# A change to a kernel

A Trainium2 kernel in raw Bass. Each change is traced through the code before it is run; then its result is given, and at the end why.

## The inputs

From the reference program:

~~~python
D_MODEL = 1024
BATCH = 1
SEQ = 256
DEPTH = 2
GRID_W = 64
CTX_LEN = 256
HEAD_DIM = 64
MLA_HEADS = D_MODEL // (2 * HEAD_DIM)
MLA_Q_RANK = 3 * D_MODEL // 8
MLA_KV_RANK = D_MODEL // 4
MLA_NOPE = HEAD_DIM
MLA_ROPE = HEAD_DIM // 2
MLA_QK = MLA_NOPE + MLA_ROPE
MLA_V = HEAD_DIM
NA_HEADS = D_MODEL // (2 * HEAD_DIM)
NA_WIN_ROWS = 8
NA_WIN_COLS = 16
D_IN = MLA_Q_RANK + MLA_KV_RANK + MLA_ROPE + 3 * NA_HEADS * HEAD_DIM
ROPE_THETA = 10000.0
Q_BLOCK = 128
CONV_WIDTH = 31
PEER_HEADS = 8
PEER_N_KEYS = 128
PEER_N_EXPERTS = PEER_N_KEYS * PEER_N_KEYS
PEER_TOPK = 16
PEER_KEY_DIM = 256
PEER_TOKEN_BLOCK = 128
EPS = 1e-6
CHUNK = 64
RMS_EPS = 1e-6
D_FF = 2816
DA_HEADS = 4
DA_HEAD_DIM = 64
DA_V_DIM = 2 * DA_HEAD_DIM
DA_WIDTH = DA_HEADS * DA_V_DIM
ML_HEADS = 4
ML_QK_DIM = 64
ML_V_DIM = 128
ML_WIDTH = ML_HEADS * ML_V_DIM
ML_CONV = 4
ML_QK_COLS = 2 * ML_HEADS * ML_QK_DIM
MIX_WIDTH = DA_WIDTH + ML_WIDTH
SPLIT_IDX = tuple(int(s) for s in np.cumsum(COLS)[:-1])
def setup_inputs(seed=0):
    out = dict(first_inputs(seed))
    for name, value in second_inputs(seed + 1).items():
        if name != "x":
            out[name + "_2"] = value
    return out
def setup_inputs(seed=0):
    import zlib
    import numpy as np
    out = dict(_drawn_inputs(seed))
    spreads = {}
    factors = {'g_norm1': 2.741,
     'mla_g_qa': 8.0,
     'mla_g_kva': 4.627,
     'mla_g_q': 8.0,
     'mla_g_k': 8.0,
     'na_g_q': 8.0,
     'na_g_k': 8.0,
     'na_rpb': 6.724,
     'conv_b_pw1': 18.234,
     'conv_b_ln': 8.297,
     'ml_conv_b_2': 7.95,
     'g_norm2': 3.027,
     'conv_b_dw': 8.0,
     'conv_g_ln': 2.979,
     'conv_b_pw2': 3.104}
    for name, (base, spread) in spreads.items():
        noise = np.random.default_rng([zlib.crc32(name.encode()), seed]).standard_normal(out[name].shape)
        drawn = base * np.exp(spread * noise) if base else spread * noise
        out[name] = jnp.asarray(drawn.astype(out[name].dtype))
    for name, factor in factors.items():
        out[name] = (out[name] * factor).astype(out[name].dtype)
    return out
~~~

## The kernel

This version passes the check below. Parts that the changes do not touch are left out, as marked.

~~~python
import itertools
import math
from collections import namedtuple
from contextlib import ExitStack
import numpy as np
import concourse.bass as bass
from concourse import mybir
F32 = mybir.dt.float32
F32R = mybir.dt.float32r
U32 = mybir.dt.uint32
ALU = mybir.AluOpType
ACT = mybir.ActivationFunctionType
AX_X = mybir.AxisListType.X
P = 128
D = 1024
KC = D // P
# ... lines 17 to 40 left out
HALF = D // 2
# ... lines 42 to 48 left out
PICKS = H * TB * TOPK
# ... lines 50 to 63 left out
ARENA_PAIRS = 10
PAIR_RING = ARENA_PAIRS + 4
# ... lines 66 to 188 left out
        before, plan.bank_set = plan.bank_set, banks
# ... lines 190 to 310 left out
def bass_two_blocks(nc, stream, mod_rows_in, c_rows, x_cols, ctx_cols, cols_in, const_in, tab_attn, tab_mix, rpb_windows, keys_in, gain_rows,
# ... lines 312 to 315 left out
    with ExitStack() as ctx:
# ... lines 317 to 320 left out
        weights = sb("weights", [P, SLOTS, D])
# ... lines 322 to 324 left out
        w_hi = sb("w_hi", [P, 2, D], F32R)
        w_lo = sb("w_lo", [P, 2, D], F32R)
# ... lines 327 to 335 left out
        mod_rows = sb("mod_rows", [P, 4, HALF])
        rstd = sb("rstd", [P, 2, T])
        small = sb("small", [P, 256])
        arena = sb("arena", [P, T * NKEY])
        ps = ctx.enter_context(nc.psum_tensor("ps", [P, 8, 512], F32))
        h_tok = h_res[:, :, :].rearrange("p c t -> p (c t)").rearrange("p (b n) -> p b n", b=TB)
        x_tok = sq[:, :].rearrange("p (b n) -> p b n", b=TB)
        row_root = sb("row_root", [P, 4, TB])
        stat = sb("stat", [P, 3, 32])
        raw_max, neg_max, row_sum = stat[:, 0], stat[:, 1], stat[:, 2]
        da_stat = small[:, 0:8 * AHEAD].rearrange("p (b n) -> p b n", b=AHEAD)
        def bank(pr):
            return ps[:, pr.bank, :]
        def y_tok(b):
            return ps[:, 2 * b:2 * b + 2, :].rearrange("p b n -> p (b n)")
        def col(name, k=0, n=1, rows=slice(0, P)):
            return cols[rows, COL[name][0] + k:COL[name][0] + k + n]
        def const(name, rows=slice(0, P), a=0, b=None):
            first, n = CON[name]
            return con[rows, first + a:first + (n if b is None else b)]
        def carve(sizes):
            at, got = 0, {}
            for name, n in sizes:
                got[name] = arena[:, at:at + n]
                at += n
            assert at <= T * NKEY, at
            return got
        A = carve([("a2", KC * S2), ("ctx", KC * T), ("cq", 3 * T), ("ckv", 2 * S2), ("kr", S2),
                   ("qn", 4 * T), ("kn", 4 * S2), ("vn", 4 * S2), ("qm", H * T), ("km", H * S2), ("vm", 4 * S2),
                   ("tab", 2 * T + TB * T), ("nb", TB * H * T), ("oT", KC * T), ("pt", 2 * 4 * T), ("spare", D)])
        mod_flat = mod_rows[:, :, :].rearrange("p q n -> p (q n)")
        a2 = A["a2"].rearrange("p (c t) -> p c t", c=KC)
        ctx_t = A["ctx"].rearrange("p (c t) -> p c t", c=KC)
        cq = A["cq"].rearrange("p (c t) -> p c t", c=3)
        ckv = A["ckv"].rearrange("p (c t) -> p c t", c=2)
        kr = A["kr"]
        qn = A["qn"].rearrange("p (c t) -> p c t", c=4)
        kn = A["kn"].rearrange("p (c t) -> p c t", c=4)
        vn = A["vn"].rearrange("p (b n) -> p b n", b=4)
        qm = A["qm"].rearrange("p (h t) -> p h t", h=H)
        km = A["km"].rearrange("p (h t) -> p h t", h=H)
        vm = A["vm"].rearrange("p (b n) -> p b n", b=4)
        cos_m, sin_m = A["tab"][:, 0:T], A["tab"][:, T:2 * T]
        na_mask = A["tab"][:, 2 * T:].rearrange("p (b k) -> p b k", b=TB)
        nb = A["nb"].rearrange("p (b r h k) -> p b r h k", b=TB, r=T // GRID_W, h=H)
        oT = A["oT"].rearrange("p (c t) -> p c t", c=KC)
        hn_buf = [sq[:, :], sq[:, :], sq[:, :], A["a2"][:, 0:KC * T], sq[:, :]]
        probs = A["a2"][:, 0:AHEAD * S2].rearrange("p (b k) -> p b k", b=AHEAD)
        shifted = A["a2"][:, AHEAD * S2:2 * AHEAD * S2].rearrange("p (b k) -> p b k", b=AHEAD)
        rope_tmp = A["ctx"][:, 0:S2]
        kv_rstd = A["ctx"][:, S2:2 * S2]
        p_turn = [A[name][:, 4 * T * e:4 * T * (e + 1)].rearrange("p (k t) -> p k t", k=4)
                  for name in ("ctx", "pt") for e in range(2)]
        R = carve([("keys", 2 * H * NKEY), ("hb", TB * D), ("q", LEAD * 2 * T), ("s", LEAD * TB * 2 * NKEY),
                   ("s2", TB * 2 * NKEY), ("tv", 64), ("ti", 64), ("tf", 64), ("cand", TB * 256), ("cand2", TB * 256),
                   ("bv", 32), ("bp", 32), ("ab", 128), ("eq", TB * 256), ("res", 64), ("inv", 1), ("idx", PICKS),
                   ("gate", PICKS), ("raw", PICKS), ("act", PICKS), ("w", PICKS), ("diag", DIAGS * P),
                   ("uv", ARENA_PAIRS * 2 * D)])
        sub_keys = R["keys"].rearrange("p (m n) -> p m n", m=2 * H)
        h_rows = R["hb"].rearrange("p (b n) -> p b n", b=TB)
        pq = R["q"].rearrange("p (r e t) -> p r e t", r=LEAD, e=2)
        score = R["s"].rearrange("p (r b e k) -> p r b e k", r=LEAD, b=TB, e=2)
        score2 = R["s2"].rearrange("p (b e k) -> p b e k", b=TB, e=2)
        top_v = R["tv"].rearrange("p (b e k) -> p b e k", b=TB, e=2)
        top_i = R["ti"].bitcast(U32).rearrange("p (b e k) -> p b e k", b=TB, e=2)
        top_f = R["tf"].rearrange("p (b e k) -> p b e k", b=TB, e=2)
        cand = R["cand"].rearrange("p (b k) -> p b k", b=TB)
        cand2 = R["cand2"].rearrange("p (b k) -> p b k", b=TB)
        best = R["bv"].rearrange("p (b k) -> p b k", b=TB)
        best_p = R["bp"].bitcast(U32).rearrange("p (b k) -> p b k", b=TB)
        ab_u = R["ab"][:, 0:64].bitcast(U32).rearrange("p (e n) -> p e n", e=2)
        ab_f = R["ab"][:, 64:128].rearrange("p (e b k) -> p e b k", e=2, b=TB)
        eq = R["eq"].rearrange("p (b k a) -> p b k a", b=TB, k=TOPK)
        pick = R["res"].rearrange("p (e b k) -> p e b k", e=2, b=TB)
        expert = R["idx"].bitcast(U32)
        gate, act_raw, act_out, act_w = R["gate"], R["raw"], R["act"], R["w"]
        diag = R["diag"].rearrange("p (r n) -> p r n", r=DIAGS)
        arena_pairs = R["uv"].rearrange("p (r n) -> p r n", r=ARENA_PAIRS)
        split_pairs = [w_hi[:, :, :].rearrange("p r n -> p (r n)"), w_lo[:, :, :].rearrange("p r n -> p (r n)"),
                       a_hi[:, :, :].rearrange("p c t -> p (c t)"), a_lo[:, :, :].rearrange("p c t -> p (c t)")]
# ... lines 416 to 421 stand in the diff
            return pair[:, 0:D], pair[:, D:2 * D]
        y_rows = sq[:, :].rearrange("p (b n) -> p b n", b=2 * TB)
        act_ring = sq[:, 0:2 * T].rearrange("p (b t) -> p b t", b=2)
        v_full = sq[:, 2 * T:4 * T].rearrange("p (b t) -> p b t", b=2)
        PAD = T + TAPS - 1
        V = carve([("diags", EARLY_TAPS * P), ("pad", KC * PAD), ("acc", KC * T), ("sg", 4 * T), ("tmp", 2 * T), ("rows", 3 * D)])
        padded = V["pad"].rearrange("p (c t) -> p c t", c=KC)
        tap_diags = [R[name][:, P * k:P * (k + 1)] for name, n in (("keys", EARLY_TAPS), ("uv", TAP_ROWS * KC)) for k in range(n)]
        assert len(tap_diags) >= TAPS * len(TAPPED)
        acc = V["acc"].rearrange("p (c t) -> p c t", c=KC)
        sig = V["sg"].rearrange("p (b t) -> p b t", b=4)
        pw_tmp = V["tmp"].rearrange("p (b t) -> p b t", b=2)
        M = carve([("z", 16 * T), ("vd", TB * 512), ("vl", TB * 512), ("tab", 6 * T), ("rt", 2 * 2 * T),
                   ("sh", AHEAD * 2 * T), ("pr", AHEAD * 2 * T), ("dif", AHEAD * T), ("pt", 2 * 2 * T), ("y", KC * T),
                   ("cv", 4 * T), ("g", 10 * T), ("ut", 8), ("arg", 4 * T), ("e", 4 * T), ("w", 4 * T),
                   ("emn", 2 * T), ("den", 2 * T)])
        z = M["z"].rearrange("p (c t) -> p c t", c=16)
        vd = M["vd"].rearrange("p (b n) -> p b n", b=TB)
        vl = M["vl"].rearrange("p (b n) -> p b n", b=TB)
        cos_d, sin_d = M["tab"][:, 0:T], M["tab"][:, T:2 * T]
        da_mask = M["tab"][:, 2 * T:4 * T].rearrange("p (b k) -> p b k", b=TB)
        causal = M["tab"][:, 4 * T:6 * T].rearrange("p (b k) -> p b k", b=TB)
        da_rt = M["rt"].rearrange("p (b c t) -> p b c t", b=2, c=2)
        da_sh = M["sh"].rearrange("p (b c t) -> p b c t", b=AHEAD, c=2)
        da_pr = M["pr"].rearrange("p (b c t) -> p b c t", b=AHEAD, c=2)
        da_dif = M["dif"].rearrange("p (b t) -> p b t", b=AHEAD)
        da_turn = M["pt"].rearrange("p (b k t) -> p b k t", b=2, k=TB)
        gains_post = arena[:, T * NKEY - len(BLOCKS) * D:].rearrange("p (s n) -> p s n", n=D)
        y_t = M["y"].rearrange("p (c t) -> p c t", c=KC)
        conv = M["cv"].rearrange("p (c t) -> p c t", c=4)
        grow = M["g"].rearrange("p (c t) -> p c t", c=10)
        u_t = M["ut"].rearrange("p (b h) -> p b h", b=TB)
        ml_arg = M["arg"].rearrange("p (b s t) -> p b s t", b=2, s=TB)
        ml_e = M["e"].rearrange("p (b s t) -> p b s t", b=2, s=TB)
        ml_w = M["w"].rearrange("p (b s t) -> p b s t", b=2, s=TB)
        ml_emn = M["emn"].rearrange("p (b t) -> p b t", b=2)
        ml_den = M["den"].rearrange("p (b t) -> p b t", b=2)
        heads = [(P, A["qn"], NOPE, "na_g_q"), (P, A["kn"], NOPE, "na_g_k"), (QK, A["qm"][0:QK, :], QK, "g_q"),
                 (QK, A["km"][0:QK, 0:4 * S2], QK, "g_k"), (QK, A["km"][0:QK, 4 * S2:8 * S2], QK, "g_k")]
        halves = lambda a: [a[:, 0:D], a[:, D:2 * D]]
        c_row = mod_flat[:, 0:D]
        row_ring = halves(A["oT"]) + halves(A["pt"]) + [A["spare"], mod_flat[:, D:2 * D], A["ctx"][:, D:2 * D]]
        late_rows = [V["rows"][:, D * k:D * (k + 1)] for k in range(3)] + \
            [R["uv"][:, D * (TAP_ROWS + k):D * (TAP_ROWS + k + 1)] for k in range(LATE_ROWS - 3)]
        mod_at = [(l, m) for l, first, end in ADA_PARTS[1:] for m in range(4 * first, 4 * end)]
        W_BASE, F_BASE = {}, {}
        for f in range(2 * LAYERS):
            F_BASE[f] = FF_TILES * f
            W_BASE["ffn", f] = FF_TILES * f
        SPLIT_BASE, PART_BASE = {}, {}
        for f in range(2 * LAYERS):
            key = ("ffn", f)
            SPLIT_BASE[key], PART_BASE[key] = 3 * FF_TILES * f, 5 * FF_TILES * f
        A_BASE = {key: KC * place for place, key in enumerate(BLOCKS)}
        PARTS = {key: 5 * FF_TILES for key in PART_BASE}
        slot_loaded = [sem(f"slot_loaded{s}") for s in range(SLOTS)]
        tile_done = [sem(f"tile_done{s}") for s in range(SLOTS)]
        hi_ready = sem("hi_ready")
        lo_first = sem("lo_first")
        part_used = sem("part_used")
        mix_hi = sem("mix_hi")
        mix_lo_first = sem("mix_lo_first")
        mix_used = sem("mix_used")
        a_hi_ready = sem("a_hi_ready")
        a_lo_ready = sem("a_lo_ready")
        bank_ready = [sem(f"bank_ready{b}") for b in range(BANKS)]
        bank_taken = [sem(f"bank_taken{b}") for b in range(BANKS)]
        x_loaded = sem("x_loaded")
        ctx_loaded = sem("ctx_loaded")
        consts_loaded = sem("consts_loaded")
        cols_first = sem("cols_first")
        cond_zero = sem("cond_zero")
        bias_loaded = sem("bias_loaded")
        table_loaded = sem("table_loaded")
        dve_order = sem("dve_order")
        cond_ready = sem("cond_ready")
        mod_turned = sem("mod_turned")
        c_row_loaded = sem("c_row_loaded")
        c_row_ready = sem("c_row_ready")
        row_landed = [sem(f"row_landed{r}") for r in range(ROW_RING)]
# ... lines 502 to 526 left out
        assert all(k % PAIR_RING < ARENA_PAIRS for k in range(TURNED, PICKS))
        pair_landed = [sem(f"pair_landed{r}") for r in range(PAIR_RING)]
        dot_done = sem("dot_done")
# ... lines 530 to 591 left out
        def landed(l, pick_no):
            before = l * len(range(pick_no % PAIR_RING, PICKS, PAIR_RING))
            return 16 * (before + pick_no // PAIR_RING + 1)
# ... lines 595 to 597 left out
        squared = {"peer0": sq[:, :], "late0": sq[:, :], "conv": R["uv"][:, (TAP_ROWS - 2) * D:TAP_ROWS * D],
# ... lines 599 to 660 left out
        def _(pool):
# ... lines 662 to 689 left out
            def peer(l):
                base = PICKS * l
                for k in range(PICKS):
                    if k % TOPK == 0:
                        pool.wait_ge(expert_ready, CHOICES * l + k // TOPK + 1)
                    if base + k >= PAIR_RING:
                        pool.wait_ge(v_used, base + k - PAIR_RING + 1)
# ... lines 697 to 699 left out
                    rounded = k % PAIR_RING >= ARENA_PAIRS
                    pool.indirect_dma_start(
                        out=pair_of(k), out_offset=None, in_=experts[l].bitcast(F32R) if rounded else experts[l],
                        in_offset=bass.IndirectOffsetOnAxis(ap=expert[:, k:k + 1], axis=0)) \
                        .then_inc(pair_landed[k % PAIR_RING], 16)
# ... lines 705 to 712 left out
        def _(act):
# ... lines 714 to 755 left out
            def root(pr, key):
                inverse_root(pr, rstd[:, NORMS[key] % 2, norm_cols.get(key, slice(0, T))], D)
# ... lines 758 to 780 left out
            def pre_row(s, b):
# ... lines 782 to 785 left out
                row_root_of(2 * s, b, old_rows(s, b), 1.0 / D, "eps")
            def scale_last(s):
                act.wait_ge(rows_rooted, TB * (2 * s + 1))
                act.activation(scaled_rows(s)[:, 1, HALF:D], old_rows(s, 1)[:, HALF:D], ACT.Copy,
                               scale=row_root[:, 2, 1:2]).then_inc(scaled_second, 1)
            def post_rows(s, done, count, halved):
                scale, eps = (4.0 / D, "eps4") if halved else (1.0 / D, "eps")
# ... lines 793 to 923 left out
            def peer(l):
                pl = PL["peer", l]
                key = f"peer{l}"
                base = PICKS * l
# ... lines 928 to 942 left out
                def first_head(b, products, pr):
# ... lines 944 to 946 left out
                    for half, row in enumerate(pl["rows"][2 * b:2 * b + 2]):
                        copy_product(row, h_rows[:, b, HALF * half:HALF * (half + 1)], bank(row))
# ... lines 949 to 952 left out
                def gelu(first, end):
                    act.wait_ge(dot_done, base + end)
                    act.activation(act_out[:, first:end], act_raw[:, first:end], ACT.Gelu).then_inc(gelu_done, 1)
                def diagonals(n):
                    act.wait_ge(weighed, WEIGHED * l + n + 1)
                    for k in range(SPAN * n, SPAN * (n + 1)):
                        if base + k >= DIAGS:
                            act.wait_ge(v_used, base + k - DIAGS + 1)
# ... lines 961 to 984 left out
                act.wait_ge(v_used, base + PICKS - TOPK)
                for half in range(2):
                    act.activation(y_rows[:, half, :], ps[:, half, :], ACT.Copy).then_inc(y_copied, 1)
            def conv_phase():
# ... lines 989 to 1013 left out
                inverse_root(pl["var"], rstd[:, 0, :], D)
# ... lines 1015 to 1019 left out
            def ffn(f):
# ... lines 1021 to 1039 left out
                base = PART_BASE["ffn", f]
# ... lines 1041 to 1044 left out
                def part(i, n):
                    return lambda: act.wait_ge(part_used, i * 20 + (base + n))
# ... lines 1047 to 1068 left out
                post_rows(s, part_used, base + PARTS["ffn", f], True)
# ... lines 1070 to 1202 left out
        def _(pe):
# ... lines 1204 to 1466 left out
            def peer(l):
                pl = PL["peer", l]
                base = PICKS * l
# ... lines 1470 to 1483 left out
                def values(n):
                    b = n % PER_HEAD // PER_CHOICE
                    for k in range(SPAN * n, SPAN * (n + 1)):
                        pe.wait_ge(diag_ready, TURNED * l + k + 1)
                        pe.wait_ge(pair_landed[k % PAIR_RING], landed(l, k))
# ... lines 1489 to 1574 left out
            def ffn(f):
                pl = PL["ffn", f]
                s = BLOCKS.index(("ffn", f))
                base = W_BASE["ffn", f]
# ... lines 1579 to 1591 left out
                def second(q, i, o, start=False):
                    pe.wait_ge(w_ready, i * 4 + (base + q + 1))
# ... lines 1594 to 1606 left out
                pe.wait_ge(w_ready, 5 * 4 + (base + 2))
# ... lines 1608 to 1737 left out
        def _(dve):
# ... lines 1739 to 1956 left out
                        row_max(i + SOFTMAX_AHEAD)
                for m, pr in enumerate(pl["out"]):
                    wait_product(dve, pr)
                    x = h_res[:, m, block_cols[0]]
                    taken(dve.scalar_tensor_tensor(out=x, in0=bank(pr)[:, 0:P], scalar=mod[:, 0, 16 + m, 0:1],
                                                   in1=x, op0=ALU.mult, op1=ALU.add), pr)
                wait_taken(dve, pl["out"][7])
            def peer(l):
                pl = PL["peer", l]
                base = PICKS * l
                def normed(key, pr, b):
                    apply_norm(key, pr, lambda c: h_res[:, c, block_cols[b]], lambda c: gain[:, (2, 4)[l], c:c + 1],
                               lambda c: a_in[:, c, block_cols[b]], scaled_ready)
                def late_add(m):
                    pr = pl["late"][m // 4]
                    x, y = h_res[:, m, block_cols[1]], bank(pr)[:, P * (m % 4):P * (m % 4 + 1)]
                    if m % 4 == 0:
                        wait_product(dve, pr)
                    if l == 0:
                        dve.scalar_tensor_tensor(out=x, in0=y, scalar=mod[:, 0, 16 + m, 0:1], in1=x, op0=ALU.mult,
                                                 op1=ALU.add).then_inc(late_added, 1)
                    else:
                        tmp = pw_tmp[:, m % 2, 0:P]
                        link(dve.tensor_scalar(tmp, y, col("b_pw2", m), mod[:, 1, 16 + m, 0:1], ALU.add, ALU.mult))
                        dve.tensor_tensor(x, x, tmp, ALU.add).then_inc(late_added, 1)
                    if m % 4 == 3:
                        dve.wait_ge(late_added, KC * l + m + 1)
                        dve.sem_inc(bank_taken[pr.bank], 1)
                normed(f"peer{l}", pl["norm"], 0)
                def top16(rows):
                    for values, scratch, top, index in rows:
                        ins = dve.max(top[:, 0:8], values)
                    link(ins)
                    for values, scratch, top, index in rows:
                        dve.max_index(index[:, 0:8], top[:, 0:8], values)
                    for values, scratch, top, index in rows:
                        ins = dve.match_replace(scratch, top[:, 0:8], values, LOWEST)
                    link(ins)
                    for values, scratch, top, index in rows:
                        ins = dve.max(top[:, 8:16], scratch)
                    link(ins)
                    for values, scratch, top, index in rows:
                        ins = dve.max_index(index[:, 8:16], top[:, 8:16], scratch)
                    link(ins)
                def choose(c):
                    h, b = c // TB, c % TB
                    wait_taken(dve, pl["keys"][h] if c else pl["lead_keys"])
                    top16([(score[:, h % LEAD, b, e, :], score2[:, b, e, :], top_v[:, b, e, :], top_i[:, b, e, :])
                           for e in range(2)])
                    dve.tensor_copy(top_f[:, b], top_i[:, b])
                    link(dve.tensor_tensor(cand[:, b].rearrange("p (i j) -> p i j", i=TOPK),
                                           top_v[:, b, 0, :].unsqueeze(2).to_broadcast([P, TOPK, TOPK]),
                                           top_v[:, b, 1, :].unsqueeze(1).to_broadcast([P, TOPK, TOPK]), ALU.add))
                    top16([(cand[:, b, :], cand2[:, b, :], best[:, b, :], best_p[:, b, :])])
                    part = gate[:, TOPK * c:TOPK * (c + 1)]
                    dve.tensor_tensor(part, best[:, b], best[:, b, 0:1].to_broadcast([P, TOPK]),
                                      ALU.subtract).then_inc(logits_ready, 1)
                    places = ab_u.rearrange("p e (b k) -> p e b k", b=TB)
                    dve.tensor_scalar(places[:, 0, b], best_p[:, b], 4, None, ALU.logical_shift_right)
                    link(dve.tensor_scalar(places[:, 1, b], best_p[:, b], 15, None, ALU.bitwise_and))
                    link(dve.tensor_copy(ab_f[:, :, b], places[:, :, b]))
                    for e in range(2):
                        link(dve.tensor_tensor(eq[:, b], const("iota", a=0, b=TOPK).unsqueeze(1)
                                               .to_broadcast([P, TOPK, TOPK]),
                                               ab_f[:, e, b].unsqueeze(2).to_broadcast([P, TOPK, TOPK]),
                                               ALU.is_equal))
                        link(dve.tensor_tensor(eq[:, b], eq[:, b], top_f[:, b, e, :].unsqueeze(1)
                                               .to_broadcast([P, TOPK, TOPK]), ALU.mult))
                        link(dve.reduce_sum(pick[:, e, b], eq[:, b], AX_X))
                    dve.scalar_tensor_tensor(out=expert[:, TOPK * c:TOPK * (c + 1)], in0=pick[:, 0, b],
                                             scalar=float(NKEY), in1=pick[:, 1, b], op0=ALU.mult,
                                             op1=ALU.add).then_inc(expert_ready, 1)
                def settle(c):
                    part = gate[:, TOPK * c:TOPK * (c + 1)]
                    dve.wait_ge(gate_exp, CHOICES * l + c + 1)
                    link(dve.reduce_sum(R["inv"], part, AX_X))
                    link(dve.reciprocal(R["inv"], R["inv"]))
                    link(dve.tensor_tensor(part, part, R["inv"].to_broadcast([P, TOPK]), ALU.mult))
                def dots(n, first, end):
                    b = n % PER_HEAD // PER_CHOICE
# ... lines 2037 to 2043 stand in the diff
                        slice(TURNED + n - GROUPS, TURNED + n - GROUPS + 1)
                    dve.wait_ge(gelu_done, WEIGHED * l + n + 1)
                    dve.tensor_tensor(act_w[:, part], act_out[:, part], gate[:, part], ALU.mult).then_inc(weighed, 1)
                def add_row(k):
                    row, w = rows_of_pair(k)[1], act_w[:, k:k + 1]
                    dve.wait_ge(weighed, WEIGHED * l + GROUPS + k - TURNED + 1)
                    if k == TURNED:
                        link(dve.tensor_scalar(row, row, w, None, ALU.mult))
                    else:
                        link(dve.scalar_tensor_tensor(out=row, in0=row, scalar=w, in1=rows_of_pair(k - 1)[1],
                                                      op0=ALU.mult, op1=ALU.add))
                choose(0)
                for m in range(KC):
                    late_add(m)
                normed(f"late{l}", pl["late_norm"], 1)
                for n in range(GROUPS):
                    if n % PER_CHOICE == 0 and n < TB * PER_CHOICE:
                        wait_taken(dve, pl["rows"][2 * n // PER_CHOICE + 1])
                    dots(n, SPAN * n, SPAN * n + 1)
                    if n:
                        weigh(n - 1)
                    dots(n, SPAN * n + 1, SPAN * (n + 1))
                    if n % PER_CHOICE == 0:
                        settle(n // PER_CHOICE)
                    if n in CHOOSE_AT:
                        choose(CHOOSE_AT[n])
                dots(GROUPS, TURNED, TURNED + 1)
                weigh(GROUPS - 1)
                for k in range(TURNED, PICKS):
                    if k + 1 < PICKS:
                        dots(GROUPS, k + 1, k + 2)
                    weigh(GROUPS + k - TURNED)
                    add_row(k)
                    if k == TURNED and l == 0:
                        ada_rows(2)
                dve.wait_ge(v_used, base + TURNED)
                for half in range(2):
                    dve.tensor_tensor(y_rows[:, 2 + half, :], ps[:, 2 + half, :],
                                      rows_of_pair(PICKS - 1)[1][:, HALF * half:HALF * (half + 1)], ALU.add) \
                        .then_inc(y_copied, 1)
                dve.wait_ge(y_copied, 2 * TB * (l + 1))
                dve.sem_inc(v_used, LAST)
                for j, pr in enumerate(pl["back"]):
                    wait_product(dve, pr)
                    for i in range(2):
                        c = 2 * j + i
                        ins = dve.scalar_tensor_tensor(out=h_res[:, c, :], in0=bank(pr)[:, T * i:T * (i + 1)],
                                                       scalar=mod[:, l, 40 + c, 0:1], in1=h_res[:, c, :],
                                                       op0=ALU.mult, op1=ALU.add)
                    taken(ins, pr)
                if l < LAYERS - 1:
                    wait_taken(dve, pl["back"][3])
            def conv_phase():
                pl = PL["conv"]
                half = TAPS // 2
                dve.memset(padded[:, :, 0:half], 0.0)
                dve.memset(padded[:, :, half + T:PAD], 0.0)
                apply_norm("conv", pl["norm"], lambda c: h_res[:, c, :], lambda c: gain[:, 3, c:c + 1],
                           lambda c: a_in[:, c, :], scaled_ready)
                def gate(c):
                    pr = pl["pw1"][c]
                    dve.wait_ge(sig_ready, c + 1)
                    ins = dve.scalar_tensor_tensor(out=padded[:, c, half:half + T], in0=bank(pr)[:, 0:T],
                                                   scalar=col("b_pw1", c), in1=sig[:, c % 4, :], op0=ALU.add,
                                                   op1=ALU.mult)
                    taken(ins, pr)
                    wait_taken(dve, pr)
                    dve.sem_inc(gated_ready, 1)
                done = [0]
                def taps(chunks, between=()):
                    for j in range(TAPS):
                        for c in chunks:
                            x = padded[:, c, j:j + T]
                            w = col("w_dw", TAPS * c + j)
                            if j == 0:
                                ins = dve.tensor_scalar(acc[:, c, :], x, w, col("b_dw", c), ALU.mult, ALU.add)
                            else:
                                dve.wait_ge(tap_done, done[0] - len(chunks) + 1)
                                ins = dve.scalar_tensor_tensor(out=acc[:, c, :], in0=x, scalar=w, in1=acc[:, c, :],
                                                               op0=ALU.mult, op1=ALU.add)
# ... lines 2124 to 2139 left out
                taken(dve.scalar_tensor_tensor(out=acc, in0=bank(pr)[:, 0:T].unsqueeze(1).to_broadcast([P, KC, T]),
                                               scalar=-1.0 / D, in1=acc, op0=ALU.mult, op1=ALU.add), pr)
# ... lines 2142 to 2395 left out
def column_tile(w, m):
# ... lines 2397 to 2399 left out
    return out.transpose(1, 0, 2).reshape(P, D)
def gate_columns(w):
    out = np.zeros((D, P), np.float32)
# ... lines 2403 to 2405 left out
def value_tile(w, m):
    return w.reshape(4, 2, P, 512)[m].transpose(1, 0, 2).reshape(P, D)
def wide_tile(w, k):
    out = np.zeros((P, D), np.float32)
    out[:, 0:w.shape[1]] = w[P * k:P * (k + 1)]
    return out
def lay_out_stream(w, n_tiles):
    stream = np.zeros((n_tiles, P, D), np.float32)
# ... lines 2414 to 2557 left out
def kernel(**inputs):
# ... lines 2559 to 2566 left out
    arrays = {
        "stream": lay_out_stream(w, plan.index),
        "mod_rows_in": np.ascontiguousarray(np.concatenate(
            [w["w_ada"][l][:, 512 * first:512 * end].T.reshape(-1, P, D) for l, first, end in ADA_PARTS[1:]])),
        "c_rows": np.ascontiguousarray(np.broadcast_to(w["c"].reshape(1, D), (P, D))),
# ... lines 2572 to 2582 left out
    arrays["gain_rows"] = np.ascontiguousarray(
        np.broadcast_to(w["norm_gains_2"].reshape(2 * len(BLOCKS), D)[1::2], (P, len(BLOCKS), D)))
# ... lines 2585 to 2590 left out
    out = nc.dram_tensor("out", (P, TB, D), F32, kind="ExternalOutput").ap()
# ... lines 2592 to 2594 left out
    return np.ascontiguousarray(y.transpose(1, 0, 2).reshape(1, T, D))
~~~

## The check

Each version is built for the chip and then run in the instruction-level simulator with its race detector on. The run must end, and the outputs must be finite and agree with the reference within bounds. A version can fail by a data race, a semaphore race, a deadlock, NaN or inf, wrong values, a read of memory that it has not written, or a refusal by the build. The simulator fills memory that was never written with NaN and refuses most reads of bytes that still belong to an earlier tile.

## Change 1, to the kernel above

~~~diff
--- before.py
+++ after.py
@@ -416,6 +416,9 @@
         def pair_of(k):
             r = k % PAIR_RING
             return arena_pairs[:, r, :] if r < ARENA_PAIRS else split_pairs[r - ARENA_PAIRS]
+        def products_of(k):
+            r = k % PAIR_RING
+            return arena_pairs[:, r, 0:D] if r < ARENA_PAIRS else mod_flat[:, D:2 * D]
         def rows_of_pair(k):
             r = k % PAIR_RING
             pair = arena_pairs[:, r, :] if r < ARENA_PAIRS else split_pairs[r - ARENA_PAIRS].bitcast(F32)
@@ -2037,7 +2040,9 @@
                     for k in range(first, end):
                         u = rows_of_pair(k)[0]
                         dve.wait_ge(pair_landed[k % PAIR_RING], landed(l, k))
-                        dve.scalar_tensor_tensor(out=pair_of(k)[:, 0:D], in0=u, scalar=1.0, in1=h_rows[:, b, :], op0=ALU.mult,
+                        if k % PAIR_RING >= ARENA_PAIRS:
+                            dve.wait_ge(dot_done, base + k)
+                        dve.scalar_tensor_tensor(out=products_of(k), in0=u, scalar=1.0, in1=h_rows[:, b, :], op0=ALU.mult,
                                                  op1=ALU.mult, accum_out=act_raw[:, k:k + 1]).then_inc(dot_done, 1)
                 def weigh(n):
                     part = slice(SPAN * n, SPAN * (n + 1)) if n < GROUPS else \
~~~

### Trace

1. The diff, in order.
 - Hunk 1 adds `products_of(k)`. With `r = k % PAIR_RING`, it gives `arena_pairs[:, r, 0:D]` for r below 10, else `mod_flat[:, D:2 * D]`, the second half of SBUF tensor `mod_rows`.
 - Hunk 2, in DVE `dots`, adds `dve.wait_ge(dot_done, base + k)` for r >= 10 and moves the elementwise output from `pair_of(k)[:, 0:D]` to `products_of(k)`. `accum_out`, both inputs and the `dot_done` increment stay.

2. Names and shapes. `mod_rows` is `[P, 4, HALF]` with HALF 512, so `mod_flat` is [128, 2048] and columns 1024:2048 are [128, 1024], matching `u` and `h_rows[:, b, :]`. It is bound before `products_of`. For r < 10 the address is the old one, in place over u. For r = 10..13 the old output was an F32R view of `w_hi`, `w_lo`, `a_hi` or `a_lo`; the new one is F32 in SBUF, as are both inputs, `u` through `.bitcast(F32)`. DVE may write SBUF, and all operands start at partition 0, so no quadrant difference appears.

3. Which picks use the new place? With T = 256 and H = 8, PICKS = 8 * 2 * 16 = 256. Split picks are k = 10..13, 24..27, ..., 248..251. The assert that TURNED..255 all have k % 14 < 10 puts TURNED at 252 or later, since 251 % 14 = 13.

4. Can the new wait hang? `dot_done` rises by one per dot. At l = 0, k = 10 the wait is 10; dots 0..9 were issued before it on the same queue and give exactly 10. At k = 130 (r = 4) there is no wait; at k = 136 (r = 10) it is 136. The last is 251. For l = 1, base = 256: k = 10 waits 266, which is 256 from the first block plus ten. `dots(n, first, end)` runs ascending across both calls per group, and `weigh(n - 1)` between them needs only dots up to SPAN*n - 1. No later instruction is needed.

5. Do the writes to the single shared buffer collide? Picks 10 and 11 both write `mod_flat[:, D:2D]`. Consecutive DVE operations are no completion order by themselves, but pick 11 waits for `dot_done` 11, raised on completion of pick 10. Pick 24 waits 24, covering pick 13. Pick 10 of l = 1 waits 266, covering pick 251 of l = 0. The added wait orders every pair.

6. Does anyone need the product in its old place? `add_row` uses `rows_of_pair(k)[1]`, the second half, and only k >= TURNED, all arena slots. Gelu reads `act_raw`. PE `values` waits on `pair_landed` and takes the pair's value rows; its exact operand is left out. The u half of a split pair now keeps the gathered data, which the pool writes with `experts[l].bitcast(F32R)`, so the F32R view still has an F32R writer.

7. Is the pool's next gather into a split slot still after the read of u? It waits `v_used >= base + k - 13`. That PE use follows `diag_ready`, the diagonal follows `weighed`, `weighed` follows `gelu_done`, and gelu follows `dot_done`, raised by the dot that read u. The chain does not depend on the output address.

8. Who else owns `mod_flat[:, D:2D]`? It is an entry of `row_ring`, beside `A["spare"]` and halves of `A["oT"]`, `A["pt"]` and `A["ctx"]`. Those arena regions are attention storage, later overlaid by `R`, so the ring belongs to the early modulation phase. The uses of the ring and of `mod_rows` are left out. `mod[:, 0, 16 + m]` is already read in the attention output before `peer(0)`.

9. Does `ada_rows(2)` inside `peer(0)` clash? `c_row` is `mod_flat[:, 0:D]`, disjoint from the new output, so c survives the products. `late_rows` lie in `V["rows"]` and `R["uv"]`, not in `mod_flat`. The call comes at k == TURNED, after all split dots, whose completion `weigh` has already required through gelu. Even a scratch use of the second half there by DVE would come after products that nobody reads.

10. Weighing. Inside the printed code, the WAW on the shared buffer is closed by `dve.wait_ge(dot_done, base + k)`, and no reader needs the product. The riskiest access is the first product, at k = 10, against an earlier `row_ring` load or read of the same bytes; the separate `late_rows` for the late part and the overlay of the rest of the ring by `R` point to its being finished, though those lines are left out. The forecast is a pass.

Verdict before the run: it passes the check (chance of passing: 83 in 100).

### Result

The version passed the check.

## Why change 1 passed

A near version failed with a data race:

~~~text
RaceCondition: Single-core race (core 0)
WRITE(mod_rows) without proper synchronization with prior op WRITE(mod_rows) which is DVE instruction #420, but this WRITE is only synchronized with DVE instructions through #418.
[cut]
~~~

From that version to this one:

~~~diff
--- before.py
+++ after.py
@@ -2041,4 +2041,6 @@
                         u = rows_of_pair(k)[0]
                         dve.wait_ge(pair_landed[k % PAIR_RING], landed(l, k))
+                        if k % PAIR_RING >= ARENA_PAIRS:
+                            dve.wait_ge(dot_done, base + k)
                         dve.scalar_tensor_tensor(out=products_of(k), in0=u, scalar=1.0, in1=h_rows[:, b, :], op0=ALU.mult,
                                                  op1=ALU.mult, accum_out=act_raw[:, k:k + 1]).then_inc(dot_done, 1)
~~~

The change sends the products of every split pick, `k % PAIR_RING >= ARENA_PAIRS`, to one shared buffer, `mod_flat[:, D:2 * D]`, a part of `mod_rows`. Before it, each of the four split slots received its own product. Picks 10 to 13 now write the same 1024 columns one after another on DVE, so each write must follow completion of the one before.

The line that keeps this right is `dve.wait_ge(dot_done, base + k)`. Each dot raises `dot_done` by one, so before pick k the value `base + k` means that all earlier dots have completed. For pick 11 of the first block the wait is 11, which needs pick 10.

The near version differs only by lacking that wait and its `if`. Its message names a WRITE of `mod_rows` against a prior DVE WRITE of `mod_rows`, instruction #420, with synchronization only through #418. The pair is likely two successive split products; the message does not name the later write's source line. The rule, from the message, is that two DVE writes to the same bytes need synchronization, a wait or an explicit drain, despite their shared queue. The skill's VectorE page supports a semaphore for a same-engine read-after-write, and measures no write-after-write; harm on a chip is not run.

The trace in hindsight. The forecast was right. Step 5 decided it: the waits 11, 24 and 266 cover picks 10, 13 and 251 of the block before, recounted from one `dot_done` increment per dot. Step 4's counts also hold: at k = 10 dots 0 to 9 give 10, and 256 + 10 = 266. Step 3's split picks end at 251, since 251 % 14 = 13. 

Step 8, on earlier `row_ring` users of the same columns, and the PE operand in step 6 rested on left-out lines; step 8 inferred from the overlay of the other ring entries. Step 9's reading of `ada_rows(2)` rested partly on an unseen body. The pass settles these for the simulator only.

To carry over. When per-slot scratch outputs are merged into one buffer, check that each write follows completion of the previous write to it, by a wait or an explicit drain, even when all are on DVE, and that a wait that counts the writes' own increments, as here, has a value that covers the increment of that previous write.
